# A change to a kernel

A Trainium2 kernel in Tile. Each change is traced through the code before it is run; then its result is given, and at the end why.

## The inputs

From the reference program:

~~~python
D_MODEL = 2048
BATCH = 1
SEQ = 256
DEPTH = 1
N_HEADS = 16
HEAD_DIM = 128
ATT_WIDTH = N_HEADS * HEAD_DIM
MOBA_BLOCK = 256
MOBA_TOPK = 3
QUERY_CHUNK = 32
LRU_WIDTH = D_MODEL
LRU_BLOCKS = 16
LRU_BLOCK_W = LRU_WIDTH // LRU_BLOCKS
CONV_WIDTH = 4
LRU_C = 8.0
D_FF = int(math.ceil(8 * D_MODEL / 3 / 256)) * 256
IN_COLS = 3 * ATT_WIDTH + 2 * LRU_WIDTH + 2 * D_MODEL
SPLIT_POINTS = (ATT_WIDTH, 2 * ATT_WIDTH, 3 * ATT_WIDTH,
                3 * ATT_WIDTH + LRU_WIDTH, 3 * ATT_WIDTH + 2 * LRU_WIDTH,
                3 * ATT_WIDTH + 2 * LRU_WIDTH + D_MODEL)
EPS = 1e-6
NEG_INF = -1e30
kernel_name = "moba_rglru_gated_hybrid"
_drawn_inputs = setup_inputs
def setup_inputs(seed: int = 0) -> dict:
    key = jax.random.key(seed)
    ks = jax.random.split(key, 20)
    L = DEPTH
    nrm = lambda k, shape, fan_in: jax.random.normal(k, shape, jnp.float32) * fan_in ** -0.5
    u = jax.random.uniform(ks[11], (L, LRU_WIDTH), jnp.float32, minval=0.9, maxval=0.999)
    a0 = u ** (1.0 / LRU_C)
    lam = jnp.log(a0) - jnp.log1p(-a0)
    return {
        "x": jax.random.normal(ks[0], (BATCH, SEQ, D_MODEL), jnp.float32),
        "norm1_w": 1.0 + 0.05 * jax.random.normal(ks[1], (L, D_MODEL), jnp.float32),
        "w_in": nrm(ks[2], (L, D_MODEL, IN_COLS), D_MODEL),
        "q_norm_w": 1.0 + 0.05 * jax.random.normal(ks[3], (L, HEAD_DIM), jnp.float32),
        "k_norm_w": 1.0 + 0.05 * jax.random.normal(ks[4], (L, HEAD_DIM), jnp.float32),
        "conv_w": nrm(ks[5], (L, CONV_WIDTH, LRU_WIDTH), CONV_WIDTH),
        "conv_b": 0.01 * jax.random.normal(ks[6], (L, LRU_WIDTH), jnp.float32),
        "w_rg_a": nrm(ks[7], (L, LRU_BLOCKS, LRU_BLOCK_W, LRU_BLOCK_W), LRU_BLOCK_W),
        "b_rg_a": 0.01 * jax.random.normal(ks[8], (L, LRU_WIDTH), jnp.float32),
        "w_rg_x": nrm(ks[9], (L, LRU_BLOCKS, LRU_BLOCK_W, LRU_BLOCK_W), LRU_BLOCK_W),
        "b_rg_x": 0.01 * jax.random.normal(ks[10], (L, LRU_WIDTH), jnp.float32),
        "lru_lambda": lam,
        "w_proj_attn": nrm(ks[12], (L, ATT_WIDTH, D_MODEL), ATT_WIDTH),
        "w_proj_lru": nrm(ks[13], (L, LRU_WIDTH, D_MODEL), LRU_WIDTH),
        "w_out": nrm(ks[14], (L, D_MODEL, D_MODEL), D_MODEL),
        "norm2_w": 1.0 + 0.05 * jax.random.normal(ks[15], (L, D_MODEL), jnp.float32),
        "w_ffn_gate": nrm(ks[16], (L, D_MODEL, D_FF), D_MODEL),
        "w_ffn_up": nrm(ks[17], (L, D_MODEL, D_FF), D_MODEL),
        "w_ffn_down": nrm(ks[18], (L, D_FF, D_MODEL), D_FF),
    }
def setup_inputs(seed=0):
    import zlib
    import numpy as np
    out = dict(_drawn_inputs(seed))
    spreads = {}
    factors = {'q_norm_w': 7.271, 'k_norm_w': 7.168, 'conv_b': 3.803, 'b_rg_a': 64.0, 'b_rg_x': 64.0}
    for name, (base, spread) in spreads.items():
        noise = np.random.default_rng([zlib.crc32(name.encode()), seed]).standard_normal(out[name].shape)
        drawn = base * np.exp(spread * noise) if base else spread * noise
        out[name] = __import__('jax').numpy.asarray(drawn.astype(out[name].dtype))
    for name, factor in factors.items():
        out[name] = (out[name] * factor).astype(out[name].dtype)
    return out
~~~

## The kernel

This version passes the check below.

~~~python
import math
from contextlib import ExitStack
import numpy as np
import concourse.bass as bass
import concourse.tile as tile
from concourse import mybir
from concourse._compat import with_exitstack
F32 = mybir.dt.float32
F32R = mybir.dt.float32r
AF = mybir.ActivationFunctionType
OP = mybir.AluOpType
AX = mybir.AxisListType
P = 128
D = 2048
T = 256
H = 16
HD = 128
DFF = 5632
EPS = 1e-6
CB = 512
KT = 4
NB = D // CB
NF = DFF // CB
SCALE = HD ** -0.5
MASKED = 1e30
V_N1, V_N2, V_CW, V_CB, V_BA, V_BX, V_LAM = 0, 16, 32, 96, 112, 128, 144
V_QN, V_KN = 160, 161
NV = 162
@with_exitstack
def layer(ctx: ExitStack, tc: tile.TileContext, x, xT, vecs, w_in, w_rg_a, w_rg_x,
          w_pa, w_pl, w_out, w_g, w_u, w_d, out):
    nc = tc.nc
    pe, act, dve, pool, sync = nc.tensor, nc.scalar, nc.vector, nc.gpsimd, nc.sync
    const = ctx.enter_context(tc.tile_pool(name="const", bufs=1))
    wp = ctx.enter_context(tc.tile_pool(name="wp", bufs=1))
    arena = ctx.enter_context(tc.tile_pool(name="arena", bufs=1))
    tmp = ctx.enter_context(tc.tile_pool(name="tmp", bufs=1))
    small = ctx.enter_context(tc.tile_pool(name="small", bufs=2))
    dram = ctx.enter_context(tc.tile_pool(name="dram", bufs=1, space=bass.MemoryType.DRAM))
    psum = ctx.enter_context(tc.tile_pool(name="psum", bufs=2, space=bass.MemoryType.PSUM))
    ctx.enter_context(tc.manual_schedule())
    x_rows = x.rearrange("(h p) n -> p h n", p=P)
    xT_rows = xT.rearrange("(k p) t -> p k t", p=P)
    out_rows = out.rearrange("(k p) t -> p k t", p=P)
    pieces = []
    def block_pieces(w, col, nk):
        for k in range(0, nk, KT):
            pieces.append((w, k, col))
    plan = []
    def block(kind, j, w, col, nk):
        plan.append((kind, j, len(pieces), nk // KT))
        block_pieces(w, col, nk)
    for b in range(NB):
        for n, kind in enumerate("qkv"):
            block(kind, b, w_in, n * D + b * CB, D // P)
    for j in range(NB):
        block("ga", j, w_in, 5 * D + j * CB, D // P)
    for j in range(NB):
        block("pa", j, w_pa, j * CB, D // P)
    for b in range(NB):
        block("xr", b, w_in, 3 * D + b * CB, D // P)
        block("yr", b, w_in, 4 * D + b * CB, D // P)
    for jj in range(0, NB, 2):
        for j in (jj, jj + 1):
            block("gl", j, w_in, 6 * D + j * CB, D // P)
        for j in (jj, jj + 1):
            block("pl", j, w_pl, j * CB, D // P)
    for j in range(NB):
        block("wo", j, w_out, j * CB, D // P)
    for j in range(NF):
        block("fg", j, w_g, j * CB, D // P)
        block("fu", j, w_u, j * CB, D // P)
    for j in range(NB):
        block("fd", j, w_d, j * CB, DFF // P)
    raw, parts = {}, {}
    def load(n):
        if n >= len(pieces):
            return
        w, k, c = pieces[n]
        raw[n] = wp.tile([P, KT, CB], F32, name="w_raw", bufs=3)
        src = w[k * P:(k + KT) * P, c:c + CB].rearrange("(k p) n -> p k n", p=P)
        return src if n == 0 else sync.dma_start(raw[n], src)
    def halves_of(r, hi, lo):
        act.activation(hi, r, AF.Copy)
        dve.tensor_tensor(lo, r, hi.bitcast(F32), op=OP.subtract)
    def split(n, step=2):
        if n >= len(pieces):
            return
        parts[n] = []
        for s in range(2):
            r = raw[n][:, 2 * s:2 * s + 2, :]
            hi = wp.tile([P, 2, CB], F32R, name="w_hi", bufs=4)
            lo = wp.tile([P, 2, CB], F32R, name="w_lo", bufs=4)
            parts[n].append((hi, lo))
            if step == 2:
                halves_of(r, hi, lo)
        if step == 2:
            del raw[n]
    vec = const.tile([P, NV], F32, name="vec")
    sync.dma_start(vec, vecs)
    def v(base, k=0):
        return vec[:, base + k:base + k + 1]
    def act_block(tag, name):
        return arena.tile([P, 2, KT, T], F32R, name=name, tag=tag)
    hT = [act_block(f"h{c}", "hT") for c in range(NB)]
    xc = [tmp.tile([P, KT, T], F32, name="xc", tag=f"t{c}") for c in range(NB)]
    def load_x(c):
        sync.dma_start(xc[c], xT_rows[:, c * KT:(c + 1) * KT, :])
    def scaled_part(dst, src, base, c, k):
        s = v(base, c * KT + k)
        act.activation(dst[:, 0, k, :], src[:, k, :], AF.Copy, scale=s)
        dve.scalar_tensor_tensor(dst[:, 1, k, :], src[:, k, :], s, dst[:, 0, k, :].bitcast(F32),
                                 op0=OP.mult, op1=OP.subtract)
    def scaled_parts(dst, src, base, c):
        for k in range(KT):
            scaled_part(dst, src, base, c, k)
    src0 = load(0)
    for k in range(KT):
        sync.dma_start(xc[0][:, k], xT_rows[:, k, :])
        sync.dma_start(raw[0][:, k], src0[:, k])
    load_x(1)
    load(1)
    load_x(2)
    load(2)
    load_x(3)
    split(0, 1)
    for k in range(KT):
        scaled_part(hT[0], xc[0], V_N1, 0, k)
        hi, lo = parts[0][k // 2]
        halves_of(raw[0][:, k], hi[:, k % 2], lo[:, k % 2])
    del raw[0]
    ones = const.tile([P, P], F32, name="ones")
    ident = const.tile([P, P], F32, name="ident")
    dist = const.tile([P, 3 * P], F32, name="dist")
    mhalf = const.tile([P, 16], F32, name="mhalf")
    pool.memset(ones, 1.0)
    pool.memset(mhalf, -0.5)
    pool.affine_select(ident, ones, pattern=[[-1, P]], base=0, channel_multiplier=1,
                       compare_op=OP.is_equal, fill=0.0)
    pool.iota(dist[:, :P], pattern=[[-1, P]], base=0, channel_multiplier=1,
              allow_small_or_imprecise_dtypes=True)
    pool.iota(dist[:, P:], pattern=[[-1, 2 * P]], base=P, channel_multiplier=1,
              allow_small_or_imprecise_dtypes=True)
    pool.affine_select(dist[:, :P], dist[:, :P], pattern=[[-1, P]], base=0, channel_multiplier=1,
                       compare_op=OP.is_ge, fill=MASKED)
    pool.affine_select(dist[:, P:], dist[:, P:], pattern=[[-1, 2 * P]], base=P, channel_multiplier=1,
                       compare_op=OP.is_ge, fill=MASKED)
    def rsqrt_mean(name, ss, n, width, where=small):
        r = where.tile([P, width], F32, name=name)
        pool.tensor_scalar(r, ss, 1.0 / n, EPS, op0=OP.mult, op1=OP.add)
        pool.tensor_tensor(r, r, mhalf[:, :width], op=OP.pow)
        return r
    st = {}
    def rows_of(r):
        box = const.tile([P, T], F32, name="rb")
        def on_pe():
            t = aux()
            for h in range(2):
                pe.transpose(t[:, h * P:(h + 1) * P], r[:, h:h + 1].to_broadcast([P, P]), ident)
            later(1, lambda: act.activation(box, t[:, :T], AF.Copy))
        later(1, on_pe, True)
        return box
    def first_norm():
        ss = const.tile([P, 2], F32, name="ss1")
        xh = []
        for h in range(2):
            t = arena.tile([P, D], F32, name="x_h", tag=f"m{8 + h}")
            sync.dma_start(t, x_rows[:, h, :])
            xh.append(t)
        def square(h):
            j = arena.tile([P, D], F32, name="x_sq", tag="m10")
            act.activation(j, xh[h], AF.Square, accum_out=ss[:, h:h + 1])
            if h == 1:
                st["rstd1"] = rsqrt_mean("rstd1", ss, D, 2, const)
                st["rb1"] = rows_of(st["rstd1"])
        later(2, lambda: square(0))
        later(3, lambda: square(1))
    cpos = const.tile([P, 16], F32, name="cpos")
    cneg = const.tile([P, 16], F32, name="cneg")
    def softplus_consts():
        lam = vec[:, V_LAM:V_LAM + 16]
        a, e, z, z2, q = (const.tile([P, 16], F32, name=f"sp{i}") for i in range(5))
        dve.tensor_scalar(a, lam, -1.0, None, op0=OP.mult)
        dve.tensor_tensor(e, a, lam, op=OP.max)
        act.activation(e, e, AF.Exp, scale=-1.0)
        dve.tensor_scalar(z, e, 2.0, None, op0=OP.add)
        dve.reciprocal(z, z)
        dve.tensor_tensor(z, z, e, op=OP.mult)
        dve.tensor_tensor(z2, z, z, op=OP.mult)
        dve.tensor_scalar(q, z2, 1.0 / 19, None, op0=OP.mult)
        for n in (17, 15, 13, 11, 9, 7, 5, 3):
            dve.scalar_tensor_tensor(q, q, 1.0 / n, z2, op0=OP.add, op1=OP.mult)
        dve.scalar_tensor_tensor(q, q, 1.0, z, op0=OP.add, op1=OP.mult)
        dve.tensor_scalar(a, a, 0.0, None, op0=OP.max)
        dve.scalar_tensor_tensor(a, q, 2.0, a, op0=OP.mult, op1=OP.add)
        dve.tensor_scalar(cpos, a, 8.0, None, op0=OP.mult)
        dve.tensor_scalar(cneg, a, -8.0, None, op0=OP.mult)
    tasks = []
    now = [0]
    order = [0]
    def later(delay, fn, on_pe=False):
        order[0] += 1
        tasks.append((now[0] + delay, order[0], on_pe, fn))
    def run_due():
        due = sorted(t for t in tasks if t[0] <= now[0] and not t[2])
        for t in due:
            tasks.remove(t)
            t[3]()
        due = sorted(t for t in tasks if t[0] <= now[0] and t[2])
        if due:
            tasks.remove(due[0])
            due[0][3]()
    def aux():
        return psum.tile([P, 2 * CB], F32, name="aux", tag="aux")
    def transposed(src):
        t = aux()
        tv = t.rearrange("p (k h t) -> p k h t", k=KT, h=2)
        for k in range(KT):
            for h in range(2):
                pe.transpose(tv[:, k, h, :], src[:, h, k * P:(k + 1) * P], ident)
        return t
    def parts_of(dst, src):
        halves_of(src, dst[:, 0], dst[:, 1])
    def half_tile(tag, name, pool_=None, **kw):
        return (pool_ or tmp).tile([P, 2, CB], F32, name=name, tag=tag, **kw)
    def rows(r):
        return r[:, None, :].to_broadcast([P, KT, T])
    def feat(t):
        return t.rearrange("p (k t) -> p k t", k=KT)
    def feat_tile(tag, name, pool_=None):
        return (pool_ or tmp).tile([P, KT, T], F32, name=name, tag=tag)
    attT, lruT, merged, h2T, mid = [], [], [], [], []
    heads = {}
    def qk_done(kind, b, acc):
        def evac():
            s = half_tile("t0" if kind == "q" else "t1", kind + "s")
            for h in range(2):
                act.activation(s[:, h], acc[:, h], AF.Copy, scale=st["rstd1"][:, h:h + 1])
            sq = half_tile("m8", "sq", arena)
            dve.tensor_tensor(sq, s, s, op=OP.mult)
            ss = small.tile([P, 8], F32, name="ss")
            dve.tensor_reduce(ss, sq.rearrange("p h (n d) -> p (h n) d", d=HD), axis=AX.X, op=OP.add)
            r = rsqrt_mean("rq", ss, HD, 8)
            def scale():
                sv = s.rearrange("p h (n d) -> p (h n) d", d=HD)
                dve.tensor_tensor(sv, sv, r[:, :, None].to_broadcast([P, 8, HD]), op=OP.mult)
                def on_pe():
                    t = transposed(s)
                    def after():
                        d = arena.tile([P, KT, T], F32, name=kind + "T", tag="m4" if kind == "q" else "m5")
                        act.activation(d.rearrange("p k t -> p (k t)"), t, AF.Copy,
                                       scale=v(V_QN if kind == "q" else V_KN))
                        heads[kind, b] = d
                        if kind == "k":
                            scores(b)
                    later(1, after)
                later(1, on_pe, True)
            later(1, scale)
        later(3 if kind == "q" and b == 0 else 1, evac)
    def v_done(b, acc):
        def evac():
            s = half_tile(f"m{9 + b % 2}", "vs", arena)
            for h in range(2):
                act.activation(s[:, h], acc[:, h], AF.Copy, scale=st["rstd1"][:, h:h + 1])
            heads["v", b] = s
        later(1, evac)
    def scores(b):
        box = {}
        def on_pe(pair):
            qT, kT = heads["q", b], heads["k", b]
            t = aux().rearrange("p (a n) -> p a n", a=2)
            for a in range(2):
                hd = 2 * pair + a
                pe.matmul(t[:, a, :P], qT[:, hd, :P], kT[:, hd, :P], start=True, stop=True)
                pe.matmul(t[:, a, P:3 * P], qT[:, hd, P:], kT[:, hd, :], start=True, stop=True,
                          skip_group_check=True)
            def after():
                if pair == 0:
                    box["z"] = arena.tile([P, KT, 3 * P], F32, name="z", tag="m6")
                z = box["z"]
                for a in range(2):
                    hd = 2 * pair + a
                    slope = 2.0 ** (-8.0 * (KT * b + hd + 1) / H)
                    dve.scalar_tensor_tensor(z[:, hd], dist, -slope / SCALE, t[:, a, :3 * P],
                                             op0=OP.mult, op1=OP.add)
                if pair == 1:
                    mx = small.tile([P, 2, KT], F32, name="mx")
                    dve.tensor_reduce(mx[:, 0], z[:, :, :P], axis=AX.X, op=OP.max)
                    dve.tensor_reduce(mx[:, 1], z[:, :, P:], axis=AX.X, op=OP.max)
                    dve.tensor_scalar(mx, mx, -SCALE, None, op0=OP.mult)
                    later(1, lambda: exps(z, mx))
            later(1, after)
        def exps(z, mx):
            sums = small.tile([P, 2, KT], F32, name="sums")
            for hd in range(KT):
                for h, sl in ((0, slice(0, P)), (1, slice(P, 3 * P))):
                    act.activation(z[:, hd, sl], z[:, hd, sl], AF.Exp, bias=mx[:, h, hd:hd + 1],
                                   scale=SCALE, accum_out=sums[:, h, hd:hd + 1])
            later(1, lambda: normal(z, sums))
        def normal(z, sums):
            dve.reciprocal(sums, sums)
            for hd in range(KT):
                for h, sl in ((0, slice(0, P)), (1, slice(P, 3 * P))):
                    dve.tensor_scalar(z[:, hd, sl], z[:, hd, sl], sums[:, h, hd:hd + 1], None, op0=OP.mult)
            later(1, lambda: turn(z, 0), True)
            later(1, lambda: turn(z, 1), True)
        def turn(z, pair):
            t = aux().rearrange("p (a n) -> p a n", a=2)
            for a in range(2):
                hd = 2 * pair + a
                pe.transpose(t[:, a, :P], z[:, hd, :P], ident)
                pe.transpose(t[:, a, P:2 * P], z[:, hd, P:2 * P], ident)
                pe.transpose(t[:, a, 2 * P:3 * P], z[:, hd, 2 * P:], ident)
            def after():
                if pair == 0:
                    box["pT"] = arena.tile([P, KT, 3 * P], F32, name="pT", tag="m7")
                act.activation(box["pT"][:, 2 * pair:2 * pair + 2], t[:, :, :3 * P], AF.Copy)
                if pair == 1:
                    later(0, values, True)
            later(1, after)
        def values():
            pT, vs = box["pT"], heads["v", b]
            t = aux()
            tv = t.rearrange("p (k t) -> p k t", k=KT)
            for hd in range(KT):
                c = slice(hd * HD, (hd + 1) * HD)
                pe.matmul(tv[:, hd, :], vs[:, 0, c], pT[:, hd, :T], start=True, stop=False,
                          skip_group_check=True)
                pe.matmul(tv[:, hd, P:], vs[:, 1, c], pT[:, hd, T:], start=False, stop=True,
                          skip_group_check=True)
            def after():
                d = act_block(f"m{b}", "attT")
                parts_of(d, tv)
                attT.append(d)
            later(1, after)
        later(1, lambda: on_pe(0), True)
        later(1, lambda: on_pe(1), True)
    sg = {}
    def gate_of(s, acc):
        dve.tensor_tensor(s, acc, rows(st["rb1"]), op=OP.mult)
        act.activation(s, s, AF.Sigmoid)
    def ga_done(j, acc):
        def evac():
            if j % 2 == 0:
                sg["pair"] = arena.tile([P, 2, KT, T], F32, name="s", tag=f"m{8 + j // 2}")
            sg[j] = sg["pair"][:, j % 2]
            gate_of(sg[j], acc)
        later(1, evac)
    def pa_done(j, acc):
        later(1, lambda: dve.tensor_tensor(sg[j], acc, sg[j], op=OP.mult))
    def gl_done(j, acc):
        def evac():
            sg["l", j] = feat_tile(f"t{j % 2}", "sl")
            gate_of(sg["l", j], acc)
        later(1, evac)
    def pl_done(j, acc):
        def evac():
            s = sg["l", j]
            dve.tensor_tensor(s, acc, s, op=OP.mult)
            dve.tensor_tensor(s, s, sg[j], op=OP.add)
            d = act_block(f"m{j}", "merged")
            parts_of(d, s)
            merged.append(d)
        later(1, evac)
    lru = {}
    def xr_done(b, acc):
        wg = tmp.tile([P, 2, KT, P], F32, name="wg", tag=f"t{b % 2}")
        for i, w in enumerate((w_rg_a, w_rg_x)):
            sync.dma_start(wg[:, i], w[KT * b:KT * b + KT].rearrange("n c d -> c n d"))
        def conv():
            xp = arena.tile([P, KT, T + 4], F32, name="xp", tag="m3")
            u = arena.tile([P, KT, T], F32, name="u", tag="m0")
            dve.memset(xp[:, :, 0:3], 0.0)
            dve.tensor_tensor(xp[:, :, 3:T + 3], acc, rows(st["rb1"]), op=OP.mult)
            for n in range(KT):
                f = KT * b + n
                dve.tensor_scalar(u[:, n], xp[:, n, 0:T], v(V_CW, f), v(V_CB, f), op0=OP.mult, op1=OP.add)
                for k in range(1, 4):
                    dve.scalar_tensor_tensor(u[:, n], xp[:, n, k:k + T], v(V_CW + 16 * k, f), u[:, n],
                                             op0=OP.mult, op1=OP.add)
            later(1, lambda: gate(0, u, wg), True)
            later(1, lambda: gate(1, u, wg), True)
        def gate(i, u, wg):
            t = aux()
            for n in range(KT):
                pe.matmul(t[:, n * T:(n + 1) * T], wg[:, i, n, :], u[:, n, :], start=True, stop=True,
                          skip_group_check=True)
            def after():
                if i == 0:
                    lru["g"] = arena.tile([P, 2, KT, T], F32, name="ri", tag="m1")
                g = lru["g"]
                for n in range(KT):
                    act.activation(g[:, i, n], t[:, n * T:(n + 1) * T], AF.Sigmoid,
                                   bias=v((V_BA, V_BX)[i], KT * b + n))
                if i == 1:
                    later(1, lambda: decay(u, g))
            later(1, after)
        def decay(u, g):
            at = arena.tile([P, 2, KT, T], F32, name="at", tag="m2")
            for n in range(KT):
                f = KT * b + n
                act.activation(at[:, 0, n], g[:, 0, n], AF.Exp, scale=cneg[:, f:f + 1])
                act.activation(at[:, 1, n], g[:, 0, n], AF.Tanh, scale=cpos[:, f:f + 1])
            later(1, lambda: factor(u, g, at))
        def factor(u, g, at):
            dve.tensor_tensor(g[:, 0], at[:, 0], at[:, 0], op=OP.mult)
            dve.scalar_tensor_tensor(at[:, 1], g[:, 0], 1.0, at[:, 1], op0=OP.add, op1=OP.mult)
            dve.tensor_tensor(u, u, g[:, 1], op=OP.mult)
            later(1, lambda: act.activation(at[:, 1], at[:, 1], AF.Sqrt))
            later(2, lambda: scan(u, at))
        def scan(u, at):
            dve.tensor_tensor(u, u, at[:, 1], op=OP.mult)
            hs = arena.tile([P, KT, T], F32, name="hs", tag="m10")
            for n in range(KT):
                dve.tensor_tensor_scan(hs[:, n], at[:, 0, n], u[:, n], 0.0, OP.mult, OP.add)
            lru["h", b] = hs
        later(1, conv)
    def yr_done(b, acc):
        def evac():
            s = feat_tile(f"t{2 + b % 2}", "yr")
            dve.tensor_tensor(s, acc, rows(st["rb1"]), op=OP.mult)
            act.activation(s, s, AF.Gelu_apprx_tanh)
            later(5, lambda: product(s))
        def product(s):
            dve.tensor_tensor(s, s, lru["h", b], op=OP.mult)
            d = act_block(f"m{4 + b}", "lruT")
            parts_of(d, s)
            lruT.append(d)
        later(1, evac)
    x1d = dram.tile([P, NB, KT, T], F32, name="x1d")
    def wo_done(j, acc):
        xb = feat_tile(f"t{j % 2}", "xb")
        sync.dma_start(xb, xT_rows[:, j * KT:(j + 1) * KT, :])
        def evac():
            dve.tensor_tensor(xb, acc, xb, op=OP.add)
            pool.dma_start(x1d[:, j], xb)
            d = act_block(f"h{j}", "h2T")
            scaled_parts(d, xb, V_N2, j)
            h2T.append(d)
            if j == 0:
                st["sq"] = feat_tile("t2", "sq")
                act.activation(st["sq"], xb, AF.Square)
            else:
                q = feat_tile("t3", "sqj")
                act.activation(q, xb, AF.Square)
                dve.tensor_tensor(st["sq"], st["sq"], q, op=OP.add)
            if j == NB - 1:
                norm2()
        later(1, evac)
    def norm2():
        sq = st["sq"]
        dve.tensor_tensor(sq[:, 0:2], sq[:, 0:2], sq[:, 2:4], op=OP.add)
        dve.tensor_tensor(sq[:, 0], sq[:, 0], sq[:, 1], op=OP.add)
        def sums():
            t = aux()
            for h in range(2):
                pe.matmul(t[:, h:h + 1], sq[:, 0, h * P:(h + 1) * P], ones[:, 0:1], start=True, stop=True,
                          skip_group_check=True)
            def after():
                ss = const.tile([P, 2], F32, name="ss2")
                act.activation(ss, t[:, 0:2], AF.Copy)
                st["rb2"] = rows_of(rsqrt_mean("rstd2", ss, D, 2, const))
            later(1, after)
        later(1, sums, True)
    ff = {}
    def fg_done(j, acc):
        def evac():
            g, s = feat_tile(f"t{j % 2}", "fg"), feat_tile("t2", "fs")
            dve.tensor_tensor(g, acc, rows(st["rb2"]), op=OP.mult)
            act.activation(s, g, AF.Sigmoid)
            def silu():
                dve.tensor_tensor(g, g, s, op=OP.mult)
                ff[j] = g
            later(1, silu)
        later(4 if j == 0 else 1, evac)
    def fu_done(j, acc):
        def evac():
            u = feat_tile("t3", "fu")
            dve.tensor_tensor(u, acc, rows(st["rb2"]), op=OP.mult)
            dve.tensor_tensor(u, u, ff[j], op=OP.mult)
            d = act_block(f"m{j}", "mid")
            parts_of(d, u)
            mid.append(d)
        later(3 if j == 0 else 1, evac)
    def fd_done(j, acc):
        xb = feat_tile(f"t{j % 2}", "x1")
        sync.dma_start(xb, x1d[:, j])
        def evac():
            dve.tensor_tensor(xb, acc, xb, op=OP.add)
            sync.dma_start(out_rows[:, j * KT:(j + 1) * KT], xb)
        if j < NB - 1:
            later(1, evac)
        else:
            ff["last"] = (xb, acc)
    def last_evac(f):
        xb, acc = ff["last"]
        dve.tensor_tensor(xb[:, f], acc[:, f], xb[:, f], op=OP.add)
        (sync, act)[f % 2].dma_start(out_rows[:, (NB - 1) * KT + f], xb[:, f])
    left = {"pa": attT, "pl": lruT, "wo": merged, "fg": h2T, "fu": h2T, "fd": mid}
    done = {"q": lambda b, a: qk_done("q", b, a), "k": lambda b, a: qk_done("k", b, a), "v": v_done,
            "ga": ga_done, "pa": pa_done, "xr": xr_done, "yr": yr_done, "gl": gl_done, "pl": pl_done,
            "wo": wo_done, "fg": fg_done, "fu": fu_done, "fd": fd_done}
    def tokens_first(acc, a, n, first, last):
        for k in range(KT):
            hi, lo = (p[:, k % 2, :] for p in parts[n][k // 2])
            for h in range(2):
                ah, al = (a[:, s, k, h * P:(h + 1) * P] for s in range(2))
                o = acc[:, h, :]
                pe.matmul(o, ah, hi, start=(first and k == 0), stop=False)
                pe.matmul(o, ah, lo, start=False, stop=False)
                pe.matmul(o, al, hi, start=False, stop=(last and k == KT - 1))
    def features_first(acc, a, n, first, last, order=None):
        for k, f in order or [(k, f) for k in range(KT) for f in range(KT)]:
            hi, lo = (p[:, k % 2, f * P:(f + 1) * P] for p in parts[n][k // 2])
            ah, al = a[:, 0, k, :], a[:, 1, k, :]
            o = acc[:, f, :]
            pe.matmul(o, hi, ah, start=(first and k == 0 and f % 2 == 0), stop=False, skip_group_check=True)
            pe.matmul(o, hi, al, start=False, stop=False, skip_group_check=True)
            pe.matmul(o, lo, ah, start=False, stop=(last and k == KT - 1), skip_group_check=True)
    for kind, j, n0, count in plan:
        rows_first = kind in "qkv"
        acc = psum.tile([P, 2, CB] if rows_first else [P, KT, T], F32, name="acc", tag="acc")
        src = left.get(kind, hT)
        for i in range(count):
            n = n0 + i
            if n:
                load(n + 2)
            if 0 < n + 1 < NB:
                scaled_parts(hT[n + 1], xc[n + 1], V_N1, n + 1)
            split(n + 1)
            first, last = i == 0, i == count - 1
            if rows_first:
                tokens_first(acc, src[i], n, first, last)
            elif n < len(pieces) - 1:
                features_first(acc, src[i], n, first, last)
            else:
                done[kind](j, acc)
                for f in range(KT):
                    features_first(acc, src[i], n, first, last, [(k, f) for k in range(KT)])
                    last_evac(f)
                break
            del parts[n]
            if n == 1:
                first_norm()
            if n == 48:
                softplus_consts()
            if last:
                done[kind](j, acc)
            run_due()
            now[0] += 1
    while tasks:
        run_due()
        now[0] += 1
_INS = ["x", "xT", "vecs", "w_in", "w_rg_a", "w_rg_x", "w_proj_attn", "w_proj_lru", "w_out",
        "w_ffn_gate", "w_ffn_up", "w_ffn_down"]
def kernel(**inputs):
    import concourse.bacc as bacc
    from concourse.bass_utils import run_bass_kernel_spmd
    a = {k: np.asarray(v) for k, v in inputs.items()}
    def cols(v):
        return v.reshape(-1, P).T
    given = {
        "x": a["x"][0],
        "xT": a["x"][0].T,
        "vecs": np.concatenate(
            [cols(a["norm1_w"][0]), cols(a["norm2_w"][0])]
            + [cols(a["conv_w"][0, k]) for k in range(4)]
            + [cols(a[k][0]) for k in ("conv_b", "b_rg_a", "b_rg_x", "lru_lambda", "q_norm_w", "k_norm_w")],
            axis=1),
    }
    for k in _INS[3:]:
        given[k] = a[k][0]
    nc = bacc.Bacc("TRN2", target_bir_lowering=False, num_devices=1)
    arrays, args = {}, []
    for name in _INS:
        arr = np.ascontiguousarray(given[name])
        arrays[f"in_{name}"] = arr
        args.append(nc.dram_tensor(f"in_{name}", arr.shape, mybir.dt.from_np(arr.dtype), kind="ExternalInput").ap())
    args.append(nc.dram_tensor("out_0", (D, T), F32, kind="ExternalOutput").ap())
    with tile.TileContext(nc) as tc:
        layer(tc, *args)
    r = run_bass_kernel_spmd(nc, [arrays], core_ids=[0])
    return np.ascontiguousarray(r.results[0]["out_0"].T).reshape(1, T, D)
~~~

## The check

Each version is built for the chip and then run in the instruction-level simulator with its race detector on. The run must end, and the outputs must be finite and agree with the reference within bounds. A version can fail by a data race, a semaphore race, a deadlock, NaN or inf, wrong values, a read of memory that it has not written, or a refusal by the build. The simulator fills memory that was never written with NaN and refuses most reads of bytes that still belong to an earlier tile. Tile gives a tile its slot at its first write; tiles of one tag take their slots in the order in which the code first writes them, while other ready work may be reordered; a deadlock over slots is found when the kernel is built.

## Change 1, to the kernel above

~~~diff
--- before.py
+++ after.py
@@ -60,11 +60,9 @@
     for b in range(NB):
         block("xr", b, w_in, 3 * D + b * CB, D // P)
         block("yr", b, w_in, 4 * D + b * CB, D // P)
-    for jj in range(0, NB, 2):
-        for j in (jj, jj + 1):
-            block("gl", j, w_in, 6 * D + j * CB, D // P)
-        for j in (jj, jj + 1):
-            block("pl", j, w_pl, j * CB, D // P)
+        block("gl", b, w_in, 6 * D + b * CB, D // P)
+    for j in range(NB):
+        block("pl", j, w_pl, j * CB, D // P)
     for j in range(NB):
         block("wo", j, w_out, j * CB, D // P)
     for j in range(NF):
@@ -96,6 +94,9 @@
                 halves_of(r, hi, lo)
         if step == 2:
             del raw[n]
+    first = const.tile([P, 1], F32, name="first")
+    dve.memset(first, 1.0)
+    act.activation(first, first, AF.Copy, scale=first)
     vec = const.tile([P, NV], F32, name="vec")
     sync.dma_start(vec, vecs)
     def v(base, k=0):
@@ -160,21 +161,32 @@
             later(1, lambda: act.activation(box, t[:, :T], AF.Copy))
         later(1, on_pe, True)
         return box
-    def first_norm():
-        ss = const.tile([P, 2], F32, name="ss1")
-        xh = []
-        for h in range(2):
-            t = arena.tile([P, D], F32, name="x_h", tag=f"m{8 + h}")
-            sync.dma_start(t, x_rows[:, h, :])
-            xh.append(t)
-        def square(h):
-            j = arena.tile([P, D], F32, name="x_sq", tag="m10")
-            act.activation(j, xh[h], AF.Square, accum_out=ss[:, h:h + 1])
-            if h == 1:
-                st["rstd1"] = rsqrt_mean("rstd1", ss, D, 2, const)
-                st["rb1"] = rows_of(st["rstd1"])
-        later(2, lambda: square(0))
-        later(3, lambda: square(1))
+    def square(c, src, tags, name):
+        if c == 0:
+            st["sq"] = feat_tile(tags[0], "sq", tags[2])
+            act.activation(st["sq"], src, AF.Square)
+        else:
+            q = feat_tile(tags[1], "sqj", tags[2])
+            act.activation(q, src, AF.Square)
+            dve.tensor_tensor(st["sq"], st["sq"], q, op=OP.add)
+        if c == NB - 1:
+            norm(name)
+    def norm(name):
+        sq = st["sq"]
+        dve.tensor_tensor(sq[:, 0:2], sq[:, 0:2], sq[:, 2:4], op=OP.add)
+        dve.tensor_tensor(sq[:, 0], sq[:, 0], sq[:, 1], op=OP.add)
+        def sums():
+            t = aux()
+            for h in range(2):
+                pe.matmul(t[:, h:h + 1], sq[:, 0, h * P:(h + 1) * P], ones[:, 0:1], start=True, stop=True,
+                          skip_group_check=True)
+            def after():
+                ss = const.tile([P, 2], F32, name="ss" + name)
+                act.activation(ss, t[:, 0:2], AF.Copy)
+                st["rstd" + name] = rsqrt_mean("rstd" + name, ss, D, 2, const)
+                st["rb" + name] = rows_of(st["rstd" + name])
+            later(1, after)
+        later(1, sums, True)
     cpos = const.tile([P, 16], F32, name="cpos")
     cneg = const.tile([P, 16], F32, name="cneg")
     def softplus_consts():
@@ -211,7 +223,7 @@
             tasks.remove(due[0])
             due[0][3]()
     def aux():
-        return psum.tile([P, 2 * CB], F32, name="aux", tag="aux")
+        return psum.tile([P, 2 * CB], F32, name="aux", tag="aux", bufs=1)
     def transposed(src):
         t = aux()
         tv = t.rearrange("p (k h t) -> p k h t", k=KT, h=2)
@@ -220,7 +232,15 @@
                 pe.transpose(tv[:, k, h, :], src[:, h, k * P:(k + 1) * P], ident)
         return t
     def parts_of(dst, src):
-        halves_of(src, dst[:, 0], dst[:, 1])
+        act.activation(dst[:, 0], src, AF.Copy)
+        later(1, lambda: dve.tensor_tensor(dst[:, 1], src, dst[:, 0].bitcast(F32), op=OP.subtract))
+    def gather(acc, dst, then):
+        def half(g):
+            d = dst[:, 2 * g:2 * g + 2]
+            act.activation(d, acc[g][:, :, 1, :], AF.Copy)
+            dve.tensor_tensor(d, acc[g][:, :, 0, :], d, op=OP.add)
+        later(0, lambda: half(0))
+        later(1, lambda: (half(1), then()))
     def half_tile(tag, name, pool_=None, **kw):
         return (pool_ or tmp).tile([P, 2, CB], F32, name=name, tag=tag, **kw)
     def rows(r):
@@ -336,51 +356,60 @@
         later(1, lambda: on_pe(0), True)
         later(1, lambda: on_pe(1), True)
     sg = {}
-    def gate_of(s, acc):
-        dve.tensor_tensor(s, acc, rows(st["rb1"]), op=OP.mult)
+    def gate_of(s):
+        dve.tensor_tensor(s, s, rows(st["rb1"]), op=OP.mult)
         act.activation(s, s, AF.Sigmoid)
     def ga_done(j, acc):
-        def evac():
-            if j % 2 == 0:
-                sg["pair"] = arena.tile([P, 2, KT, T], F32, name="s", tag=f"m{8 + j // 2}")
-            sg[j] = sg["pair"][:, j % 2]
-            gate_of(sg[j], acc)
-        later(1, evac)
+        if j % 2 == 0:
+            sg["pair"] = arena.tile([P, 2, KT, T], F32, name="s", tag=f"m{8 + j // 2}")
+        sg[j] = sg["pair"][:, j % 2]
+        gather(acc, sg[j], lambda: gate_of(sg[j]))
     def pa_done(j, acc):
-        later(1, lambda: dve.tensor_tensor(sg[j], acc, sg[j], op=OP.mult))
+        t = feat_tile(f"t{j % 2}", "pa")
+        gather(acc, t, lambda: dve.tensor_tensor(sg[j], t, sg[j], op=OP.mult))
     def gl_done(j, acc):
-        def evac():
-            sg["l", j] = feat_tile(f"t{j % 2}", "sl")
-            gate_of(sg["l", j], acc)
-        later(1, evac)
+        if j < 2:
+            s = (lru["u"], lru["h"])[j][:, 1]
+        else:
+            s = feat_tile(f"t{2 + j}", "sl")
+        sg["l", j] = s
+        gather(acc, s, lambda: gate_of(s))
     def pl_done(j, acc):
-        def evac():
-            s = sg["l", j]
-            dve.tensor_tensor(s, acc, s, op=OP.mult)
-            dve.tensor_tensor(s, s, sg[j], op=OP.add)
+        t = feat_tile(f"t{j % 2}", "pl")
+        def then():
+            dve.tensor_tensor(t, t, sg["l", j], op=OP.mult)
+            dve.tensor_tensor(t, t, sg[j], op=OP.add)
             d = act_block(f"m{j}", "merged")
-            parts_of(d, s)
+            parts_of(d, t)
             merged.append(d)
-        later(1, evac)
+        gather(acc, t, then)
     lru = {}
     def xr_done(b, acc):
         wg = tmp.tile([P, 2, KT, P], F32, name="wg", tag=f"t{b % 2}")
         for i, w in enumerate((w_rg_a, w_rg_x)):
             sync.dma_start(wg[:, i], w[KT * b:KT * b + KT].rearrange("n c d -> c n d"))
-        def conv():
-            xp = arena.tile([P, KT, T + 4], F32, name="xp", tag="m3")
-            u = arena.tile([P, KT, T], F32, name="u", tag="m0")
-            dve.memset(xp[:, :, 0:3], 0.0)
-            dve.tensor_tensor(xp[:, :, 3:T + 3], acc, rows(st["rb1"]), op=OP.mult)
-            for n in range(KT):
+        if b == 0:
+            lru["u"] = arena.tile([P, 2, KT, T], F32, name="u", tag="m0")
+            lru["h"] = arena.tile([P, 2, KT, T], F32, name="hs", tag="m10")
+        u, hs = lru["u"][:, 0], lru["h"][:, 0]
+        xp = arena.tile([P, KT, T + 4], F32, name="xp", tag="m3")
+        dve.memset(xp[:, :, 0:3], 0.0)
+        xv = xp[:, :, 3:T + 3]
+        def scaled():
+            dve.tensor_tensor(xv, xv, rows(st["rb1"]), op=OP.mult)
+            conv(0)
+            later(1, lambda: conv(1))
+        def conv(g):
+            for n in (2 * g, 2 * g + 1):
                 f = KT * b + n
                 dve.tensor_scalar(u[:, n], xp[:, n, 0:T], v(V_CW, f), v(V_CB, f), op0=OP.mult, op1=OP.add)
                 for k in range(1, 4):
                     dve.scalar_tensor_tensor(u[:, n], xp[:, n, k:k + T], v(V_CW + 16 * k, f), u[:, n],
                                              op0=OP.mult, op1=OP.add)
-            later(1, lambda: gate(0, u, wg), True)
-            later(1, lambda: gate(1, u, wg), True)
-        def gate(i, u, wg):
+            if g == 1:
+                later(1, lambda: gate(0), True)
+                later(1, lambda: gate(1), True)
+        def gate(i):
             t = aux()
             for n in range(KT):
                 pe.matmul(t[:, n * T:(n + 1) * T], wg[:, i, n, :], u[:, n, :], start=True, stop=True,
@@ -393,108 +422,89 @@
                     act.activation(g[:, i, n], t[:, n * T:(n + 1) * T], AF.Sigmoid,
                                    bias=v((V_BA, V_BX)[i], KT * b + n))
                 if i == 1:
-                    later(1, lambda: decay(u, g))
+                    later(1, lambda: decay(g))
             later(1, after)
-        def decay(u, g):
+        def decay(g):
             at = arena.tile([P, 2, KT, T], F32, name="at", tag="m2")
             for n in range(KT):
                 f = KT * b + n
                 act.activation(at[:, 0, n], g[:, 0, n], AF.Exp, scale=cneg[:, f:f + 1])
                 act.activation(at[:, 1, n], g[:, 0, n], AF.Tanh, scale=cpos[:, f:f + 1])
-            later(1, lambda: factor(u, g, at))
-        def factor(u, g, at):
+            later(1, lambda: factor(g, at))
+        def factor(g, at):
             dve.tensor_tensor(g[:, 0], at[:, 0], at[:, 0], op=OP.mult)
             dve.scalar_tensor_tensor(at[:, 1], g[:, 0], 1.0, at[:, 1], op0=OP.add, op1=OP.mult)
             dve.tensor_tensor(u, u, g[:, 1], op=OP.mult)
             later(1, lambda: act.activation(at[:, 1], at[:, 1], AF.Sqrt))
-            later(2, lambda: scan(u, at))
-        def scan(u, at):
+            later(2, lambda: scan(at))
+        def scan(at):
             dve.tensor_tensor(u, u, at[:, 1], op=OP.mult)
-            hs = arena.tile([P, KT, T], F32, name="hs", tag="m10")
             for n in range(KT):
                 dve.tensor_tensor_scan(hs[:, n], at[:, 0, n], u[:, n], 0.0, OP.mult, OP.add)
-            lru["h", b] = hs
-        later(1, conv)
+        gather(acc, xv, scaled)
     def yr_done(b, acc):
-        def evac():
-            s = feat_tile(f"t{2 + b % 2}", "yr")
-            dve.tensor_tensor(s, acc, rows(st["rb1"]), op=OP.mult)
+        s = feat_tile(f"t{2 + b % 2}", "yr")
+        def then():
+            dve.tensor_tensor(s, s, rows(st["rb1"]), op=OP.mult)
             act.activation(s, s, AF.Gelu_apprx_tanh)
-            later(5, lambda: product(s))
-        def product(s):
-            dve.tensor_tensor(s, s, lru["h", b], op=OP.mult)
+            later(5, product)
+        def product():
+            dve.tensor_tensor(s, s, lru["h"][:, 0], op=OP.mult)
             d = act_block(f"m{4 + b}", "lruT")
             parts_of(d, s)
             lruT.append(d)
-        later(1, evac)
+        gather(acc, s, then)
     x1d = dram.tile([P, NB, KT, T], F32, name="x1d")
+    res = {}
+    def residual(j, src):
+        res[j] = feat_tile(f"t{j % 2}", "xb")
+        sync.dma_start(res[j], src)
+    def add(xb, acc, f):
+        for s in (1, 0):
+            dve.tensor_tensor(xb[:, f], acc[f.start // 2][:, f.start % 2:(f.stop - 1) % 2 + 1, s, :],
+                              xb[:, f], op=OP.add)
     def wo_done(j, acc):
-        xb = feat_tile(f"t{j % 2}", "xb")
-        sync.dma_start(xb, xT_rows[:, j * KT:(j + 1) * KT, :])
-        def evac():
-            dve.tensor_tensor(xb, acc, xb, op=OP.add)
+        xb = res[j]
+        def then():
+            add(xb, acc, slice(2, 4))
             pool.dma_start(x1d[:, j], xb)
             d = act_block(f"h{j}", "h2T")
             scaled_parts(d, xb, V_N2, j)
             h2T.append(d)
-            if j == 0:
-                st["sq"] = feat_tile("t2", "sq")
-                act.activation(st["sq"], xb, AF.Square)
-            else:
-                q = feat_tile("t3", "sqj")
-                act.activation(q, xb, AF.Square)
-                dve.tensor_tensor(st["sq"], st["sq"], q, op=OP.add)
-            if j == NB - 1:
-                norm2()
-        later(1, evac)
-    def norm2():
-        sq = st["sq"]
-        dve.tensor_tensor(sq[:, 0:2], sq[:, 0:2], sq[:, 2:4], op=OP.add)
-        dve.tensor_tensor(sq[:, 0], sq[:, 0], sq[:, 1], op=OP.add)
-        def sums():
-            t = aux()
-            for h in range(2):
-                pe.matmul(t[:, h:h + 1], sq[:, 0, h * P:(h + 1) * P], ones[:, 0:1], start=True, stop=True,
-                          skip_group_check=True)
-            def after():
-                ss = const.tile([P, 2], F32, name="ss2")
-                act.activation(ss, t[:, 0:2], AF.Copy)
-                st["rb2"] = rows_of(rsqrt_mean("rstd2", ss, D, 2, const))
-            later(1, after)
-        later(1, sums, True)
+            square(j, xb, ("t2", "t3", tmp), "2")
+        later(0, lambda: add(xb, acc, slice(0, 2)))
+        later(1, then)
     ff = {}
     def fg_done(j, acc):
-        def evac():
-            g, s = feat_tile(f"t{j % 2}", "fg"), feat_tile("t2", "fs")
-            dve.tensor_tensor(g, acc, rows(st["rb2"]), op=OP.mult)
+        g = feat_tile(f"t{j % 2}", "fg")
+        def scaled():
+            s = feat_tile("t2", "fs")
+            dve.tensor_tensor(g, g, rows(st["rb2"]), op=OP.mult)
             act.activation(s, g, AF.Sigmoid)
-            def silu():
-                dve.tensor_tensor(g, g, s, op=OP.mult)
-                ff[j] = g
-            later(1, silu)
-        later(4 if j == 0 else 1, evac)
+            later(1, lambda: silu(s))
+        def silu(s):
+            dve.tensor_tensor(g, g, s, op=OP.mult)
+            ff[j] = g
+        gather(acc, g, lambda: later(3 if j == 0 else 0, scaled))
     def fu_done(j, acc):
-        def evac():
-            u = feat_tile("t3", "fu")
-            dve.tensor_tensor(u, acc, rows(st["rb2"]), op=OP.mult)
+        u = feat_tile("t3", "fu")
+        def scaled():
+            dve.tensor_tensor(u, u, rows(st["rb2"]), op=OP.mult)
             dve.tensor_tensor(u, u, ff[j], op=OP.mult)
             d = act_block(f"m{j}", "mid")
             parts_of(d, u)
             mid.append(d)
-        later(3 if j == 0 else 1, evac)
+        gather(acc, u, lambda: later(2 if j == 0 else 0, scaled))
     def fd_done(j, acc):
-        xb = feat_tile(f"t{j % 2}", "x1")
-        sync.dma_start(xb, x1d[:, j])
-        def evac():
-            dve.tensor_tensor(xb, acc, xb, op=OP.add)
+        xb = res[j]
+        def then():
+            add(xb, acc, slice(2, 4))
             sync.dma_start(out_rows[:, j * KT:(j + 1) * KT], xb)
-        if j < NB - 1:
-            later(1, evac)
-        else:
-            ff["last"] = (xb, acc)
-    def last_evac(f):
-        xb, acc = ff["last"]
-        dve.tensor_tensor(xb[:, f], acc[:, f], xb[:, f], op=OP.add)
+        later(0, lambda: add(xb, acc, slice(0, 2)))
+        later(1, then)
+    def last_evac(acc, f):
+        xb = res[NB - 1]
+        add(xb, acc, slice(f, f + 1))
         (sync, act)[f % 2].dma_start(out_rows[:, (NB - 1) * KT + f], xb[:, f])
     left = {"pa": attT, "pl": lruT, "wo": merged, "fg": h2T, "fu": h2T, "fd": mid}
     done = {"q": lambda b, a: qk_done("q", b, a), "k": lambda b, a: qk_done("k", b, a), "v": v_done,
@@ -509,17 +519,21 @@
                 pe.matmul(o, ah, hi, start=(first and k == 0), stop=False)
                 pe.matmul(o, ah, lo, start=False, stop=False)
                 pe.matmul(o, al, hi, start=False, stop=(last and k == KT - 1))
-    def features_first(acc, a, n, first, last, order=None):
-        for k, f in order or [(k, f) for k in range(KT) for f in range(KT)]:
-            hi, lo = (p[:, k % 2, f * P:(f + 1) * P] for p in parts[n][k // 2])
-            ah, al = a[:, 0, k, :], a[:, 1, k, :]
-            o = acc[:, f, :]
-            pe.matmul(o, hi, ah, start=(first and k == 0 and f % 2 == 0), stop=False, skip_group_check=True)
-            pe.matmul(o, hi, al, start=False, stop=False, skip_group_check=True)
-            pe.matmul(o, lo, ah, start=False, stop=(last and k == KT - 1), skip_group_check=True)
+    def features_first(acc, a, n, first, last, fs=range(KT)):
+        for g in range(2):
+            mine = [(k, f) for k in range(KT) for f in fs if f // 2 == g]
+            for k, f in mine:
+                hi, lo = (p[:, k % 2, f * P:(f + 1) * P] for p in parts[n][k // 2])
+                o = acc[g][:, f % 2]
+                start, stop = first and k == 0, last and k == KT - 1
+                pe.matmul(o, hi, a[:, :, k, :], start=start, stop=False, skip_group_check=True)
+                pe.matmul(o[:, 0, :], lo, a[:, 0, k, :], start=False, stop=stop, skip_group_check=True)
     for kind, j, n0, count in plan:
         rows_first = kind in "qkv"
-        acc = psum.tile([P, 2, CB] if rows_first else [P, KT, T], F32, name="acc", tag="acc")
+        if rows_first:
+            acc = psum.tile([P, 2, CB], F32, name="acc", tag="acc", bufs=3)
+        else:
+            acc = [psum.tile([P, 2, 2, T], F32, name="acc", tag="acc", bufs=3) for g in range(2)]
         src = left.get(kind, hT)
         for i in range(count):
             n = n0 + i
@@ -529,19 +543,22 @@
                 scaled_parts(hT[n + 1], xc[n + 1], V_N1, n + 1)
             split(n + 1)
             first, last = i == 0, i == count - 1
+            if i == count - 2 and kind == "wo":
+                residual(j, xT_rows[:, j * KT:(j + 1) * KT, :])
+            if i == count - 2 and kind == "fd":
+                residual(j, x1d[:, j])
             if rows_first:
                 tokens_first(acc, src[i], n, first, last)
             elif n < len(pieces) - 1:
                 features_first(acc, src[i], n, first, last)
             else:
-                done[kind](j, acc)
                 for f in range(KT):
-                    features_first(acc, src[i], n, first, last, [(k, f) for k in range(KT)])
-                    last_evac(f)
+                    features_first(acc, src[i], n, first, last, [f])
+                    last_evac(acc, f)
                 break
             del parts[n]
-            if n == 1:
-                first_norm()
+            if n < NB:
+                square(n, xc[n], ("m8", "m9", arena), "1")
             if n == 48:
                 softplus_consts()
             if last:
~~~

### Trace

1. The diff, hunk by hunk.
- Plan: "gl" b now follows "yr" b; all "pl" come after.
- `first`: a [P,1] const tile, memset, then scaled by itself on ScalarE.
- `first_norm` and `norm2` become `square`/`norm`; norm 1 now uses `xc`, with m8/m9.
- `aux` has bufs=1.
- `parts_of` defers its subtract one tick; `gather` is new.
- `ga`, `pa`, `gl`, `pl`, `xr`, `yr`, `wo`, `fg`, `fu`, `fd` evacuate through halves; `gl` uses spare halves of `u` (m0) and `hs` (m10), then tags t4, t5.
- `features_first` writes `acc[g]` [P,2,2,T]; acc has bufs=3, two tiles per feature block.
- Residual loads move to i == count-2; `square` runs for n < 4.

2. PSUM room. `aux` is 2*512*4 = 4096 bytes, two banks, times 1. `acc` is 4096 bytes, two banks, times 3. That makes 8 banks of 8, an exact fit.

3. Do the products add up in `features_first`? `o = acc[g][:, f % 2]` is [P,2,256] fp32 = 2048 bytes, one whole bank per f. The first matmul, `pe.matmul(o, hi, a[:, :, k, :], start=start`, has 512 columns: hi·ah goes to slot 0 and hi·al to slot 1. The second adds lo·ah into `o[:, 0, :]`. At k=0 of the first piece, start clears that bank only, and no other f lives in it; the Trainium skill's PSUM page makes a start clear the whole 2 KiB bank. Slot 1 never gets stop=True. That page measures the stop flag as having no effect, and `skip_group_check=True` is given. `values` already leaves columns :P without a stop. The sum slot0 + slot1 is formed by `gather` or `add`.

4. Do three acc slots suffice? Blocks 0–11 take slots 0,1,2 in turn; v of b=3 is in slot 2. ga0 takes 0 and 1 (q and k of b=3, evacuated by tick 44), starting at tick 48. ga1 takes 2 and 0: slot 2 is read at tick 48, and slot 0 is read by `later(0, lambda: half(0))` at tick 51, the same tick as ga0's last piece. ga1 starts at tick 52. Slot 1 is read by half(1) at tick 52, before ga2 needs it at tick 56. The pattern repeats, and every reader is written before the next writer. In `wo` and `fd` the two adds have the same delays.

5. Norm 1. square(3) runs at n=3, so `sums` runs on PE at tick 4, `after` at 5 sets `rstd1`, the transposes run at 6, the box is written at 7. The first q evacuation is at 3+3 = 6, after `rstd1`. `rb1` is first read at about tick 52. `xc[0]` is squared at tick 0, before "qs" takes t0. `sq` in m8 is read by PE at tick 4, before q's `sq` takes m8 at 6. `ones` is written before the loop. `feat_tile` is defined before `square` is called.

6. With one aux slot and a deferred subtract, does `parts_of(d, tv)` leave an aux tile live when PE wants the next? For b with B = 12b: score matmuls at B+12 and B+13, turns at B+17 and B+18. The next q's transposes are due at B+18 and run at B+19; `values`, due B+19, runs at B+20. Its `after` at B+21 copies; the subtract comes at B+22, in the first phase of `run_due`. The next k's transposes are due at B+22, in the second phase. No PE task runs at B+21. For b=3 `values` runs at 55, the copy at 56, the subtract at 57, with no later aux user until xr. Every other aux user reads at the next tick, before that tick's PE task. No wait runs backwards here.

7. Are deferred second parts written before matmuls read them? attT[3]: tick 57, pa starts at 64. lruT[3]: let yr3 end at Y; `then` Y+1, product Y+6, subtract Y+7. gl3 takes Y+1..Y+4, so pl0's i=3 is piece Y+8. One tick spare, and the entry is appended at Y+6. merged[3]: pl3 ends at Z, parts Z+1, subtract Z+2, wo0's i=3 is Z+4. mid[10]: fu10 ends at U, half 1 at U+1; `later(0, ...)` inside a running task lands at U+2; subtract U+3; fd0's i=10 is U+11.

8. The xr chain. With xr b ending at X: halves X, X+1; conv X+1, X+2; gates X+3, X+4; decay X+6; factor X+7; Sqrt X+8; scan X+9. yr's product is at (X+4)+1+5 = X+10, after the scan. The next xr ends at X+12, so its memset of `xp` (m3) follows conv at X+2, and the next conv overwrites `u[:, 0]` at X+13, past the scan. `hs[:, 0]` is rewritten at X+21.

9. The spare halves. gl0 writes `u[:, 1]` at X+8; `u` was first written at X+1. gl1 writes `hs[:, 1]` at X+20, after scan 0. Does `merged` in m0 overwrite gl0's gate? In pl0's `then`, the multiply by `sg["l", j]` comes before `act_block(f"m{j}", "merged")` is written, and the last scan on `u` (X3+9) precedes X3+13. m10 is reused only by mid[10].

10. The t tags. pl's t0/t1 follow the last `wg`, read at X3+4. pl2 retakes t0 eight ticks after pl0, whose subtract is two ticks after its end. wo0's residual in t0 comes at three pieces into wo, after pl2's subtract. wo's sq in t2 is read by PE at W+2, where W is wo's end; "fs" takes t2 at W+8. `rb2` is written at W+5, read by fg0 at W+8; silu at W+9; fu0 reads `ff[0]` at W+11. In steady state, fg ends F, scaled F+2, silu F+3; fu's scaled F+6, subtract F+7; the next fg ends F+8. fd0's residual waits on t0 from fg10, last read U+2, loaded at U+10.

11. Space, as t4 and t5 add 8192. wp: 24576+16384+16384 = 57344. arena: 15 × 8192 = 122880. tmp: 6 × 4096 = 24576. const about 4900, small 256. Total about 209960, against about 208 KiB. It fits by about 3 KB.

12. Operands. `add` reads `acc[1][:, 0:2, s, :]` for slice(2,4), `acc[f//2][:, f%2:f%2+1]` for a single f: shapes match. Each VectorE instruction has one PSUM input. ScalarE copies slot 1 before VectorE reads slot 0 of the same bank, ordered through `d`. In the last block PE writes the bank of f+1 while VectorE reads that of f. `first` is memset before ScalarE reads it; the loop later rebinds the name harmlessly. `x` is no longer read, which spoils nothing printed.

13. Weighing: no fault found. The riskiest access is the aux read by attT's late subtract, closed by `later(1, lambda: dve.tensor_tensor(dst[:, 1], ...))` falling in the first phase of B+22, before the next PE task. Next is lruT[3], with one tick spare. The expected result is a pass; what risk remains lies in the tight space total.

Verdict before the run: it passes the check (chance of passing: 88 in 100).

### Result

The version passed the check.

## Why change 1 passed

A near version read memory that it had not written, or went out of bounds:

~~~text
RuntimeError: Attempt to read data for sbuf tensor lruT_6213 (id: 792) accessed memory that's potentially conflicting with
  - pT_2597 (line 336, id: 378)
~~~

From that version to this one:

~~~diff
--- before.py
+++ after.py
@@ -398,6 +398,6 @@
         def scaled():
             dve.tensor_tensor(xv, xv, rows(st["rb1"]), op=OP.mult)
-            later(1, lambda: conv(0))
-            later(2, lambda: conv(1))
+            conv(0)
+            later(1, lambda: conv(1))
         def conv(g):
             for n in (2 * g, 2 * g + 1):
@@ -448,5 +448,5 @@
             dve.tensor_tensor(s, s, rows(st["rb1"]), op=OP.mult)
             act.activation(s, s, AF.Gelu_apprx_tanh)
-            later(6, product)
+            later(5, product)
         def product():
             dve.tensor_tensor(s, s, lru["h"][:, 0], op=OP.mult)
~~~

The place that decides is `lruT[3]`, read by `pl0`. Let yr3 end at tick Y. `gather` runs `then` at Y+1, `later(5, product)` runs at Y+6, and the deferred subtract in `parts_of` writes `dst[:, 1]` at Y+7. gl3 takes Y+1 to Y+4 and pl0 Y+5 to Y+8, so `src[3]` is read at Y+8. A tick's matmuls are issued before its `run_due()`, so Y+7 is the last tick that works.

The near version's `later(6, product)` puts product at Y+7 and the subtract at Y+8, behind the matmul that reads the second half. `lruT[3]` has tag m7, which held `pT`; only its first half was new. The message names just that pair, `lruT_6213` against `pT_2597`.

The delay of 5 needs the other hunk. With xr ending at X and `conv(0)` called at once, the scan falls at X+9 and product at X+10. The near chain put them at X+10 and X+11.

The deciding rule, that such a read is refused, comes from the check and the message; the order comes from the code.

On a chip. No chip run of this version is shown, and a pass in the simulator leaves that open.

The trace in hindsight. The forecast was right. Step 7 decided it: product Y+6, subtract Y+7, read Y+8; step 8's scan at X+9 before product at X+10 supports it.

False: step 7's "One tick spare", repeated in step 13 as "with one tick spare". Matmuls of Y+8 precede that tick's `run_due()`, so Y+7 is the last usable tick and nothing is spare; the near version, one tick later, failed. Step 13 ranked this below the aux slot, whose subtract at B+22 comes in the same tick as the next PE task.

The result settles, for the checker, step 2's exact fit of 8 banks, step 3's slot without a stop and step 11's total near 209960 bytes. No step rested on left-out lines.

To carry over. When a change defers part of a tile's write by a tick, count the last producer's tick against the first consumer's in the main loop, and check whether that tick issues its matmuls before or after its deferred tasks.
